# A change to a kernel

A Trainium2 kernel in raw Bass for eight cores. Each change is traced through the code before it is run; then its result is given, and at the end why.

## The inputs

From the reference program:

~~~python
D_MODEL = 2048
BATCH = 8
SEQ = 2048
DEPTH = 1
N_MEM = 256
HEAD_DIM = 128
ROPE_THETA = 500000.0
ROT_DIM = HEAD_DIM // 4
EPS = 1e-6
NEG = -1e30
DSWA_GROUPS = ((128, 1), (512, 4), (2048, 16))
DSWA_HEADS_PER_GROUP = 2
DSWA_HEADS = DSWA_HEADS_PER_GROUP * len(DSWA_GROUPS)
DSWA_WIDTH = DSWA_HEADS * HEAD_DIM
DSWA_OUT = DSWA_HEADS_PER_GROUP * HEAD_DIM
HY_WIDTH = 3 * D_MODEL // 8
HY_ORDER = 2
HY_SHORT = 3
HY_EMB = 33
HY_FILTER_HIDDEN = 64
HY_FAST_DECAY = 0.3
HY_SLOW_DECAY = 1.5
HY_TARGET = 1e-2
MEM_HEADS = 4
MEM_WIDTH = MEM_HEADS * HEAD_DIM
N_BRANCH = 3
D_FF = 256 * ((8 * D_MODEL // 3 + 255) // 256)
IN_WIDTH = 3 * DSWA_WIDTH + (HY_ORDER + 1) * HY_WIDTH + MEM_WIDTH + N_BRANCH * D_MODEL
IN_SPLITS = (DSWA_WIDTH, 2 * DSWA_WIDTH, 3 * DSWA_WIDTH,
             3 * DSWA_WIDTH + (HY_ORDER + 1) * HY_WIDTH,
             3 * DSWA_WIDTH + (HY_ORDER + 1) * HY_WIDTH + MEM_WIDTH)
F32 = jnp.float32
def setup_inputs(seed: int = 0) -> dict:
    key = jax.random.key(seed)
    ks = iter(jax.random.split(key, 48))
    def nrm(shape, scale):
        return scale * jax.random.normal(next(ks), shape, jnp.float32)
    def gain(shape):
        return 1.0 + 0.02 * jax.random.normal(next(ks), shape, jnp.float32)
    Lr = DEPTH
    Hf = HY_FILTER_HIDDEN
    return {
        'x': nrm((BATCH, SEQ, D_MODEL), 1.0),
        'mem': nrm((BATCH, N_MEM, D_MODEL), 1.0),
        'g_ff1': gain((Lr, D_MODEL)),
        'w_ff1_in': nrm((Lr, D_MODEL, 2 * D_FF), D_MODEL ** -0.5),
        'w_ff1_out': nrm((Lr, D_FF, D_MODEL), D_FF ** -0.5),
        'g_mix': gain((Lr, D_MODEL)),
        'w_in': nrm((Lr, D_MODEL, IN_WIDTH), D_MODEL ** -0.5),
        'a_gq': gain((Lr, HEAD_DIM)),
        'a_gk': gain((Lr, HEAD_DIM)),
        'hy_conv_w': nrm((Lr, HY_SHORT, (HY_ORDER + 1) * HY_WIDTH), HY_SHORT ** -0.5),
        'hy_conv_b': nrm((Lr, (HY_ORDER + 1) * HY_WIDTH), 0.02),
        'hy_f_w1': nrm((Lr, HY_EMB, Hf), HY_EMB ** -0.5),
        'hy_f_b1': nrm((Lr, Hf), 0.02),
        'hy_f_w2': nrm((Lr, Hf, Hf), Hf ** -0.5),
        'hy_f_b2': nrm((Lr, Hf), 0.02),
        'hy_f_w3': nrm((Lr, Hf, Hf), Hf ** -0.5),
        'hy_f_b3': nrm((Lr, Hf), 0.02),
        'hy_f_w4': nrm((Lr, Hf, HY_ORDER * 2 * HY_WIDTH), 0.1 * Hf ** -0.5),
        'hy_f_freq': gain((Lr, Hf)),
        'hy_bias': nrm((Lr, HY_ORDER, HY_WIDTH), 0.1),
        'g_mem': gain((Lr, D_MODEL)),
        'w_mem_kv': nrm((Lr, D_MODEL, 2 * MEM_WIDTH), D_MODEL ** -0.5),
        'm_gq': gain((Lr, HEAD_DIM)),
        'm_gk': gain((Lr, HEAD_DIM)),
        'w_br_a': nrm((Lr, DSWA_OUT, D_MODEL), DSWA_OUT ** -0.5),
        'w_br_b': nrm((Lr, HY_WIDTH, D_MODEL), HY_WIDTH ** -0.5),
        'w_br_c': nrm((Lr, MEM_WIDTH, D_MODEL), MEM_WIDTH ** -0.5),
        'w_out': nrm((Lr, D_MODEL, D_MODEL), D_MODEL ** -0.5),
        'g_ff2': gain((Lr, D_MODEL)),
        'w_ff2_in': nrm((Lr, D_MODEL, 2 * D_FF), D_MODEL ** -0.5),
        'w_ff2_out': nrm((Lr, D_FF, D_MODEL), D_FF ** -0.5),
        'g_post': gain((Lr, D_MODEL)),
    }
~~~

## The kernel

This version passes the check below. Parts that the changes do not touch are left out, as marked.

~~~python
import contextlib
import math
import numpy as np
import ml_dtypes
import concourse.bass as bass
import concourse.mybir as mybir
from concourse.bass_utils import run_bass_kernel_spmd
F32 = mybir.dt.float32
BF16 = mybir.dt.bfloat16
AF = mybir.ActivationFunctionType
ALU = mybir.AluOpType
D = 2048
S = 2048
DFF = 5632
NMEM = 256
EPS = 1e-6
INW = 11264
HYW = 768
NFFT = 4096
ENGS = ("pe", "act", "dve", "pool", "sp")
QUEUES = ("sp", "act", "pool")
BYTES = {F32: 4, BF16: 2}
class Res:
    __slots__ = ("lw", "rd", "rdd")
    def __init__(self, inherit=()):
        self.lw = None
        self.rd = {}
        self.rdd = []
        for p in inherit:
            self.note(p)
    def note(self, p):
        if p.dma:
            self.rdd.append(p)
        else:
            k = (p.lane, p.eng)
            q = self.rd.get(k)
            if q is None or q.n < p.n:
                self.rd[k] = p
    def users(self):
        u = list(self.rd.values()) + list(self.rdd)
        if self.lw is not None:
            u.append(self.lw)
        return u
class Op:
    __slots__ = ("eng", "fn", "deps", "dma", "need_inc", "sem", "val", "pre", "n", "lane", "cost", "nbytes", "left", "outs", "fin")
    def __init__(self, eng, lane, fn, dma, n, cost, nbytes):
        self.eng = eng
        self.lane = lane
        self.fn = fn
        self.dma = dma
        self.deps = []
        self.need_inc = False
# ... lines 53 to 61 left out
class Prog:
    def __init__(self, nc, stack, ndma=8):
        self.nc = nc
        self.S = ndma
        self.sem = {e: stack.enter_context(nc.semaphore("c_" + e)) for e in ENGS}
        self.dsem = {q: [stack.enter_context(nc.semaphore("d_%s%d" % (q, i))) for i in range(ndma)] for q in QUEUES}
        self.ops = []
        self.lane = "m"
    def add(self, eng, fn, r=(), w=(), dma=False, cost=100.0, nbytes=0, lane=None):
        op = Op(eng, lane or self.lane, fn, dma, len(self.ops), cost, nbytes)
        cd = {}
        dd = {}
        def dep(p):
            if p is None or p is op:
                return
            if p.dma:
                dd[id(p)] = p
            else:
                k = (p.lane, p.eng)
                q = cd.get(k)
                if q is None or q.n < p.n:
                    cd[k] = p
        for x in r:
            dep(x.lw)
        for x in w:
            dep(x.lw)
            for y in x.rd.values():
                dep(y)
            for y in x.rdd:
                dep(y)
        for x in r:
            x.note(op)
        for x in w:
            x.lw = op
            x.rd = {}
            x.rdd = []
        op.deps = list(cd.values()) + list(dd.values())
        self.ops.append(op)
        return op
    def schedule(self, prio, slack):
# ... lines 102 to 113 left out
        for x in ops:
            if x.left == 0:
                ready[x.n] = 0.0
        bw = {"sp": 200.0, "act": 200.0, "pool": 180.0}
        bwfree = {q: 0.0 for q in QUEUES}
        done = 0
        total = len(ops)
        while done < total:
            pick = None
            for e in heads:
                best = None
                fe = free[e]
                for k, lst in heads[e].items():
                    i = pos[e][k]
                    if i >= len(lst):
                        continue
                    x = lst[i]
                    t = ready.get(x.n)
                    if t is None:
                        continue
                    st = max(t, hold.get(x.n, 0.0), fe)
                    key = (st, prio.get((k, e), prio.get(k, 0)), x.n)
                    if best is None or key < best[0]:
                        best = (key, k, x, t)
                if best is not None and (pick is None or best[0][0] < pick[0][0]):
                    pick = (best[0], e, best[1], best[2], best[3])
            _, e, k, x, t = pick
            st = max(t, free[e])
            pos[e][k] += 1
            order[e].append(x)
            free[e] = st + x.cost
            if x.dma:
                b0 = max(st + x.cost, bwfree[e])
                bwfree[e] = b0 + x.nbytes / bw[e]
                x.fin = bwfree[e] + 3500.0
            else:
                x.fin = free[e] + 190.0
            done += 1
            for y in x.outs:
                y.left -= 1
                if y.left == 0:
                    ready[y.n] = max(p.fin - (190.0 if p.eng == "pe" and y.eng == "pe" else 0.0) for p in y.deps)
                    sl = slack.get((y.lane, y.eng), 0.0)
                    hold[y.n] = max([p.fin + sl * (3.0 if p.dma else 1.0) for p in y.deps if p.eng != y.eng or p.dma], default=0.0)
        self.est = max(free.values())
        return order
    def end(self, prio, slack):
        nc = self.nc
        order = self.schedule(prio, slack)
        for x in self.ops:
            x.deps = [p for p in x.deps if p.dma or x.dma or p.eng != x.eng or p.eng != "pe"]
            for p in x.deps:
                p.need_inc = True
        dcnt = {q: 0 for q in QUEUES}
        for e in ENGS:
            c = 0
            for x in order.get(e, []):
                if x.dma:
                    i = dcnt[e]
                    dcnt[e] += 1
                    x.sem = self.dsem[e][i % self.S]
                    x.val = 16 * (i // self.S + 1)
                    x.pre = (x.sem, 16 * (i // self.S)) if i >= self.S else None
                elif x.need_inc:
                    c += 1
                    x.sem = self.sem[e]
                    x.val = c
        final_dma = []
        for q in QUEUES:
            n = dcnt[q]
            for j in range(min(n, self.S)):
                i = n - 1 - j
                final_dma.append((self.dsem[q][i % self.S], 16 * (i // self.S + 1)))
        def emit(eng_name, e):
            wd = {}
            def wait(sem, val):
                if wd.get(id(sem), 0) >= val:
                    return
                wd[id(sem)] = val
                e.wait_ge(sem, val)
            for x in order.get(eng_name, []):
                need = {}
                for p in x.deps:
                    q = need.get(id(p.sem))
                    if q is None or q[1] < p.val:
                        need[id(p.sem)] = (p.sem, p.val)
                if x.pre is not None:
                    q = need.get(id(x.pre[0]))
                    if q is None or q[1] < x.pre[1]:
                        need[id(x.pre[0])] = x.pre
                for sv in need.values():
                    wait(*sv)
                ins = x.fn(e)
                if x.dma:
                    ins.then_inc(x.sem, 16)
                elif x.need_inc:
                    ins.then_inc(x.sem, 1)
            if eng_name == "sp":
                for sem, val in final_dma:
                    wait(sem, val)
        with nc.Block("main", no_gpsimd_drain=True) as block:
            @block.tensor
            def _(e):
                emit("pe", e)
            @block.scalar
            def _(e):
                emit("act", e)
            @block.vector
            def _(e):
                emit("dve", e)
            @block.gpsimd
            def _(e):
                emit("pool", e)
            @block.sync
            def _(e):
                emit("sp", e)
class Tile:
    __slots__ = ("t", "off", "size", "inherit", "res", "live")
    def __init__(self, t, off, size, inherit):
        self.t = t
        self.off = off
        self.size = size
        self.inherit = inherit
        self.res = {}
        self.live = True
    def R(self, key=0):
        r = self.res.get(key)
        if r is None:
            r = Res(self.inherit)
            self.res[key] = r
        return r
    def __getitem__(self, key):
        return self.t[key]
class Arena:
    def __init__(self, nc, base, limit):
        self.nc = nc
        self.base = base
        self.limit = limit
        self.tiles = []
        self.count = 0
    def at(self, name, off, shape, dt):
        size = BYTES[dt]
        for s_ in shape[1:]:
            size *= s_
        off = int(off)
        assert off % 32 == 0 and off + size <= self.limit, (name, off, size, self.limit)
        inherit = {}
        keep = []
        for t in self.tiles:
            if t.off < off + size and off < t.off + t.size:
                assert not t.live, (name, "over a live tile at", t.off, t.size)
                for r in t.res.values():
                    for p in r.users():
                        inherit[id(p)] = p
                for p in t.inherit:
                    inherit[id(p)] = p
                if t.off < off or t.off + t.size > off + size:
                    keep.append(t)
            else:
                keep.append(t)
        self.tiles = keep
        self.count += 1
        h = self.nc.alloc_sbuf_tensor_at("%s_v%d" % (name, self.count), list(shape), dt, offset=self.base + off)
        t = Tile(h, off, size, list(inherit.values()))
        self.tiles.append(t)
        return t
    def free(self, *ts):
        for t in ts:
            if isinstance(t, (list, tuple)):
                self.free(*t)
            else:
                t.live = False
KB = 1024
NTI = 16
class Ctx:
    pass
def TK(x, tb):
    return [x.R((tb * 4 + i, h)) for i in range(4) for h in range(2)]
def T1(x, t):
    return [x.R((t, h)) for h in range(2)]
def chunked(ap2d):
    return ap2d.rearrange("(k p) n -> p k n", p=128)
class Kern:
    def __init__(self, nc, P, A):
        self.nc = nc
        self.P = P
        self.A = A
        self.lane = "m"
        self.psf = nc.alloc_psum_tensor("psum", [128, 8, 512], F32)
        self.bank_r = [Res() for _ in range(8)]
        self.dram_r = {}
    def bank(self, b):
        return self.psf[:, b, :]
    def bankb(self, b):
        return self.psf[:, b, :].bitcast(BF16)
    def B(self, *bs):
        return [self.bank_r[b] for b in bs]
    def DR(self, *key):
        r = self.dram_r.get(key)
        if r is None:
            r = Res()
            self.dram_r[key] = r
        return r
    def mm(self, out, lhsT, rhs, start, stop, r, w, lane=None):
        n = rhs.free_size()
        c = max(n / 2.4 + 2.1, 110.0) * (4 if rhs.dtype == F32 else 1)
        self.P.add("pe", lambda e: e.matmul(out, lhsT=lhsT, rhs=rhs, start=start, stop=stop), r=r, w=w, cost=c, lane=lane or self.lane)
    def tr(self, out, in_, ident, r, w, lane=None):
        self.P.add("pe", lambda e: e.transpose(out=out, in_=in_, identity=ident), r=r, w=w, cost=116.0, lane=lane or self.lane)
    def act(self, out, in_, func, r, w, scale=None, bias=None, accum=None, lane=None):
        n = out.free_size()
        kw = {}
        c = 190.0 + 0.833 * n
        if scale is not None:
            kw["scale"] = scale
            c += 0.0 if isinstance(scale, float) else 93.0
        if bias is not None:
            kw["bias"] = bias
            c += 93.0
        if accum is not None:
            kw["accum_out"] = accum
            c += 190.0
        self.P.add("act", lambda e: e.activation(out=out, in_=in_, func=func, **kw), r=r, w=w, cost=c, lane=lane or self.lane)
    def acopy(self, out, in_, r, w, lane=None):
        self.P.add("act", lambda e: e.copy(out=out, in_=in_), r=r, w=w, cost=190.0 + 0.833 * out.free_size(), lane=lane or self.lane)
    def tt(self, eng, out, in0, in1, op, r, w, lane=None):
        n = out.free_size()
        c = n * 1.12 + 140 if eng == "dve" else max(n * 2.75 + 150, 560.0)
        self.P.add(eng, lambda e: e.tensor_tensor(out=out, in0=in0, in1=in1, op=op), r=r, w=w, cost=c, lane=lane or self.lane)
    def stt(self, out, in0, scalar, in1, op0, op1, r, w, lane=None):
        self.P.add("dve", lambda e: e.scalar_tensor_tensor(out=out, in0=in0, scalar=scalar, in1=in1, op0=op0, op1=op1), r=r, w=w,
                   cost=out.free_size() * 1.06 + 200, lane=lane or self.lane)
    def ts(self, out, in0, s1, s2, op0, op1, r, w, lane=None):
        n = out.free_size()
        if op1 is None:
            f = lambda e: e.tensor_scalar(out=out, in0=in0, scalar1=s1, scalar2=None, op0=op0)
        else:
            f = lambda e: e.tensor_scalar(out=out, in0=in0, scalar1=s1, scalar2=s2, op0=op0, op1=op1)
        self.P.add("dve", f, r=r, w=w, cost=n * 0.7 + 157, lane=lane or self.lane)
    def vcopy(self, out, in_, r, w, lane=None):
        self.P.add("dve", lambda e: e.tensor_copy(out=out, in_=in_), r=r, w=w, cost=out.free_size() * 1.04 + 157, lane=lane or self.lane)
    def load(self, out, in_, r=(), w=(), q="sp", lane=None):
        nb = out.free_size() * out.shape[0] * (BYTES[out.dtype] if q == "sp" else 4)
        self.P.add(q, lambda e: e.dma_start(out=out, in_=in_), r=r, w=w, dma=True, cost=1170.0 if q == "pool" else 370.0, nbytes=nb,
                   lane=lane or (self.lane + "l"))
    def store(self, out, in_, r=(), w=(), q="sp", lane=None):
        nb = in_.free_size() * 128 * BYTES[in_.dtype]
        self.P.add(q, lambda e: e.dma_start(out=out, in_=in_), r=r, w=w, dma=True, cost=1170.0 if q == "pool" else 370.0, nbytes=nb,
                   lane=lane or (self.lane + "s"))
def norm_rows(K, C, row, row_r, xb, sm, lane=None):
    K.act(xb.t[:], row, AF.Square, r=row_r, w=[xb.R(), sm.R()], accum=sm.t[:, 0:1], lane=lane)
    K.ts(sm.t[:, 1:2], sm.t[:, 0:1], 1.0 / D, EPS, ALU.mult, ALU.add, r=[], w=[sm.R()], lane=lane)
    K.tt("pool", sm.t[:, 2:3], sm.t[:, 1:2], C.mhalf.t[:, 0:1], ALU.pow, r=[C.mhalf.R()], w=[sm.R()], lane=lane)
def norm_scale_T(K, C, row, row_r, gb, xb, sm, dst, dst_r, t, banks, lane=None):
    K.stt(xb.t[:], row, sm.t[:, 2:3], gb.t[:], ALU.mult, ALU.mult, r=list(row_r) + [sm.R(), gb.R()], w=[xb.R()], lane=lane)
    if banks is None:
        for k in range(16):
            o = dst[:, k, t * 128:(t + 1) * 128]
            K.P.add("sp", lambda e, o=o, k=k: e.dma_start(out=o, in_=xb.t[:, k * 128:(k + 1) * 128], transpose=True), r=[xb.R()], w=[dst_r[k // 8]], dma=True,
                    cost=370.0, nbytes=32768, lane="xt")
        return
    for h in range(2):
        b = banks[h]
        pv = K.bankb(b).rearrange("p (k c) -> p k c", c=128)
        for k in range(8):
            K.tr(pv[:, k, :], xb.t[:, (h * 8 + k) * 128:(h * 8 + k + 1) * 128], C.identb.t[:], r=[xb.R(), C.identb.R()], w=K.B(b), lane="x")
        o = dst[:, h * 8:(h + 1) * 8, t * 128:(t + 1) * 128]
        if h == 0:
            K.acopy(o, pv, r=[], w=K.B(b) + [dst_r[0]], lane=lane)
        else:
            K.vcopy(o, pv, r=[], w=K.B(b) + [dst_r[1]], lane=lane)
def load_grow(K, gb, g_row):
    K.load(gb.t[:], g_row, w=[gb.R()])
def stage_norm1(K, C, x, g_row, xnT):
    A = K.A
    xs = [A.at("n_xs", o * KB, [128, D], F32) for o in (80, 88, 96, 164, 172, 180)]
    gb = A.at("n_gb", 104 * KB, [128, D], F32)
    xb = [A.at("n_xb", (112 + 4 * i) * KB, [128, D], BF16) for i in range(4)]
    for t in range(16):
        xr = xs[t % 6]
        K.load(xr.t[:], x[t * 128:(t + 1) * 128, :], w=[xr.R()])
        if t == 0:
            load_grow(K, gb, g_row)
        b = xb[t % 4]
        sm = C.sm[t % 4]
        norm_rows(K, C, xr.t[:], [xr.R()], b, sm)
        norm_scale_T(K, C, xr.t[:], [xr.R()], gb, b, sm, xnT.t, T1(xnT, t), t, (4, 5), lane="x")
    C.first = [xs[1].R()]
    A.free(xs, gb, xb)
PARTS = ((0, 16), (16, 16), (32, 12))
def stage_ffn(K, C, X0, G0, xnT, w_in, w_out, xin, xs, first_src, mid=None, norm=None, final=None):
    A = K.A
    xkey = "xs"
    gTs = {}
    def gt(jl):
        off = G0 + jl * 4 * KB
        return A.at("m_gT", off, [128, S], BF16)
    for jl in range(16):
        gTs[jl] = gt(jl)
    slots = [A.at("m_w", (128 + 16 * i) * KB, [128, 8192], BF16) for i in range(2)]
    sg = [A.at("m_sg", (160 + 2 * i) * KB, [128, 512], F32) for i in range(2)]
    xr4 = [A.at("m_xr", (164 + 2 * i) * KB, [128, 512], F32) for i in range(4)]
    cn = {"slot": 0, "pair": 0, "bank": 0, "xr": 0}
    w2r = None
    for pi, (j0, nj) in enumerate(PARTS):
        last = pi == 2
        if last:
            A.free(xr4, gTs[12], gTs[13], gTs[14], gTs[15])
            if mid is not None:
                mid()
            w2r = [A.at("m_w2r", o, [128, 12, 512], BF16) for o in (G0 + 48 * KB, 164 * KB, 176 * KB, 188 * KB)]
        def load_pair(j, split=False):
            sl = slots[cn["slot"] % 2]
            cn["slot"] += 1
            v = sl.t[:].rearrange("p (k a n) -> p k a n", k=16, a=2)
            if split:
                for jj in range(2):
                    for ab in range(2):
                        c0 = ab * DFF + (j + jj) * 128
                        K.load(v[:, :, ab, jj * 128:(jj + 1) * 128], chunked(w_in[:, c0:c0 + 128]), r=C.first, w=[sl.R((ab, jj))], q="pool")
                return sl, v
            K.load(v[:, :, 0, :], chunked(w_in[:, j * 128:(j + 2) * 128]), w=[sl.R(0), sl.R((0, 0)), sl.R((0, 1))], q="pool")
            K.load(v[:, :, 1, :], chunked(w_in[:, DFF + j * 128:DFF + (j + 2) * 128]), w=[sl.R(1), sl.R((1, 0)), sl.R((1, 1))], q="pool")
            return sl, v
        def unit(sl, v, jj, j, tb, first=False):
            b0 = (cn["pair"] % 2) * 2
            si = sg[cn["pair"] % 2]
            cn["pair"] += 1
            for ab in range(2):
                for k in range(16):
                    K.mm(K.bank(b0 + ab), v[:, k, ab, jj * 128:(jj + 1) * 128], xnT.t[:, k, tb * 512:(tb + 1) * 512], k == 0, k == 15,
                         r=[sl.R((ab, jj)) if first else sl.R(ab)] + TK(xnT, tb), w=K.B(b0 + ab))
            K.act(si.t[:], K.bank(b0), AF.Silu, r=[], w=K.B(b0) + [si.R()])
            g = gTs[j - j0]
            K.tt("dve", g.t[:, tb * 512:(tb + 1) * 512], K.bank(b0 + 1), si.t[:], ALU.mult, r=[si.R()], w=K.B(b0 + 1) + [g.R(tb)])
        j = j0
        if pi == 0:
            ps_ = [load_pair(j, True), load_pair(j + 2)]
            for tb in range(4):
                for q, (sl, v) in enumerate(ps_):
                    for jj in range(2):
                        unit(sl, v, jj, j + q * 2 + jj, tb, q == 0)
            j += 4
        while j < j0 + nj:
            sl, v = load_pair(j)
            for tb in range(4):
                for jj in range(2):
                    unit(sl, v, jj, j + jj, tb)
            j += 2
        if not last:
            for nb in range(4):
                sl = slots[cn["slot"] % 2]
                cn["slot"] += 1
                v = sl.t[:].rearrange("p (k n) -> p k n", k=16)
                K.load(v, chunked(w_out[j0 * 128:(j0 + 16) * 128, nb * 512:(nb + 1) * 512]), w=[sl.R(i) for i in (0, 1, (0, 0), (0, 1), (1, 0), (1, 1))], q="pool")
                for t in range(16):
                    src = first_src if pi == 0 else xs
                    xr = xr4[cn["xr"] % 4]
                    cn["xr"] += 1
                    rr = K.DR(xkey, t, nb)
                    K.load(xr.t[:], src[t * 128:(t + 1) * 128, nb * 512:(nb + 1) * 512], r=[rr], w=[xr.R()])
                    b = cn["bank"] % 4
                    cn["bank"] += 1
                    for k in range(16):
                        K.mm(K.bank(b), gTs[k].t[:, t * 128:(t + 1) * 128], v[:, k, :], k == 0, k == 15, r=[sl.R(0), gTs[k].R(t // 4)], w=K.B(b))
                    K.stt(xr.t[:], K.bank(b), 0.5, xr.t[:], ALU.mult, ALU.add, r=[], w=K.B(b) + [xr.R()])
                    K.store(xs[t * 128:(t + 1) * 128, nb * 512:(nb + 1) * 512], xr.t[:], r=[xr.R()], w=[rr])
        else:
            for nb in range(4):
                K.load(w2r[nb].t[:], chunked(w_out[j0 * 128:(j0 + 12) * 128, nb * 512:(nb + 1) * 512]), w=[w2r[nb].R()], q="pool", lane="ml2")
    A.free(slots, sg, xnT)
    rows = [A.at("m_row", (128 + 8 * i) * KB, [128, D], F32) for i in range(2)]
    gb = A.at("m_gb", 144 * KB, [128, D], F32)
    xb = [A.at("m_xb", o, [128, D], BF16) for o in (160 * KB, G0 + 60 * KB)]
    g_row = norm[0] if norm is not None else final[0]
    load_grow(K, gb, g_row)
    hT = None
    if norm is not None:
        hT = A.at("hT", X0, [128, 16, S], BF16)
    else:
        ot = [A.at("m_ot", X0 + 8 * i * KB, [128, D], F32) for i in range(2)]
    for t in range(16):
        row = rows[t % 2]
        K.load(row.t[:], xs[t * 128:(t + 1) * 128, :], r=[K.DR(xkey, t, nb) for nb in range(4)], w=[row.R()])
        for nb in range(4):
            for k in range(12):
                K.mm(K.bank(nb), gTs[k].t[:, t * 128:(t + 1) * 128], w2r[nb].t[:, k, :], k == 0, k == 11, r=[w2r[nb].R(), gTs[k].R(t // 4)], w=K.B(nb))
            K.stt(row.t[:, nb * 512:(nb + 1) * 512], K.bank(nb), 0.5, row.t[:, nb * 512:(nb + 1) * 512], ALU.mult, ALU.add, r=[], w=K.B(nb) + [row.R()])
        sm = C.sm[t % 4]
        b = xb[t % 2]
        norm_rows(K, C, row.t[:], [row.R()], b, sm, lane="x")
        if norm is not None:
            K.store(xs[t * 128:(t + 1) * 128, :], row.t[:], r=[row.R()], w=[K.DR(xkey, t, nb) for nb in range(4)])
            norm_scale_T(K, C, row.t[:], [row.R()], gb, b, sm, hT.t, T1(hT, t), t, None, lane="x")
        else:
            o = ot[t % 2]
            K.stt(o.t[:], row.t[:], sm.t[:, 2:3], gb.t[:], ALU.mult, ALU.mult, r=[row.R(), sm.R(), gb.R()], w=[o.R()], lane="x")
            K.store(final[1][t * 128:(t + 1) * 128, :], o.t[:], r=[o.R()])
    A.free(rows, gb, xb, w2r, [gTs[i] for i in range(12)])
    return hT
GROUPS = ((1, 2048), (4, 512), (16, 128))
SCALE = 1.0 / math.sqrt(128.0)
def stage_qkvm(K, C, hT, w_in, T, slots):
    A = K.A
    cosT = A.at("w_cos", 80 * KB, [128, S], F32)
    sinT = A.at("w_sin", 88 * KB, [128, S], F32)
    base = 96 * KB
    sq = [A.at("w_sq", base + i * KB, [128, 512], BF16) for i in range(2)]
    qb = [A.at("w_qb", base + (2 + i) * KB, [128, 512], BF16) for i in range(2)]
    qo = [A.at("w_qo", base + (4 + i) * KB, [128, 512], BF16) for i in range(2)]
    rstd = [A.at("w_rstd", base + (6 + 2 * i) * KB, [128, 512], F32) for i in range(2)]
    u1 = [A.at("w_u1", base + (10 + 2 * i) * KB, [128, 512], F32) for i in range(3)]
    u2 = [A.at("w_u2", base + (16 + 2 * i) * KB, [128, 512], F32) for i in range(2)]
    vs = [A.at("w_vs", base + 20 * KB + 512 * i, [128, 256], BF16) for i in range(4)]
    K.load(cosT.t[:], T.cosT, w=[cosT.R()])
    K.load(sinT.t[:], T.sinT, w=[sinT.R()])
    n = 0
    nv = 0
    for pi in (0, 1, 2, 3, 4, 5, 18, 19, 6, 7, 8):
        sl = slots[C.nslot % 3]
        C.nslot += 1
        K.load(sl.t[:], chunked(w_in[:, pi * 256:(pi + 1) * 256]), w=[sl.R()], q="pool")
        if 6 <= pi < 9:
            g = pi - 6
            d, L = GROUPS[g]
            nt = L // 128
            for i in range(16):
                r_, mt = i // nt, i % nt
                st = r_ + d * mt * 128
                b = C.nbank % 3
                C.nbank += 1
                for k in range(16):
                    K.mm(K.bank(b)[:, 0:256], hT.t[:, k, st:st + d * 127 + 1:d], sl.t[:, k, :], k == 0, k == 15,
                         r=[sl.R()] + [x_ for q in range(16) for x_ in T1(hT, q)], w=K.B(b))
                v = vs[nv % 4]
                nv += 1
                K.acopy(v.t[:], K.bank(b)[:, 0:256], r=[], w=K.B(b) + [v.R()])
                K.store(T.va_d[g, i], v.t[:], r=[v.R()], w=[K.DR("va", g, i)])
            continue
        for jj in range(2):
            j = pi * 2 + jj
            for tb in range(4):
# ... lines 556 to 568 left out
                else:
                    K.act(sq[s2].t[:], K.bank(b), AF.Square, r=[], w=K.B(b) + [sq[s2].R()])
                    K.act(u1[s3].t[:], K.bank(b), AF.Copy, r=[C.cols.R()], w=K.B(b) + [u1[s3].R()], scale=T.mq_col)
                K.mm(K.bank(3), C.onesb.t[:], sq[s2].t[:], True, True, r=[sq[s2].R(), C.onesb.R()], w=K.B(3), lane="x")
                K.act(rstd[s2].t[:], K.bank(3), AF.Ln, r=[C.epsc.R()], w=K.B(3) + [rstd[s2].R()], scale=1.0 / 128, bias=C.epsc.t[:, 0:1], lane="x")
                K.act(rstd[s2].t[:], rstd[s2].t[:], AF.Exp, r=[], w=[rstd[s2].R()], scale=-0.5, lane="x")
                if j < 12:
                    K.mm(K.bank(4), C.Rm.t[:], qb[s2].t[:], True, True, r=[qb[s2].R(), C.Rm.R()], w=K.B(4), lane="x")
                    K.tt("dve", u2[s2].t[:], K.bank(4), sinT.t[:, ts_], ALU.mult, r=[sinT.R()], w=K.B(4) + [u2[s2].R()], lane="x")
                    K.tt("dve", u1[s3].t[:], u1[s3].t[:], u2[s2].t[:], ALU.add, r=[u2[s2].R()], w=[u1[s3].R()], lane="x")
# ... lines 579 to 584 left out
def stream_memkv(K, C, mem, g_row, w_kv):
    A = K.A
    K.lane = "b"
    memT = A.at("k_memT", 172 * KB, [128, 16, NMEM], BF16)
    xs = A.at("k_xs", 180 * KB, [128, D], F32)
    gb = A.at("k_gb", 188 * KB, [128, D], F32)
    xb = A.at("k_xb", 196 * KB, [128, D], BF16)
    load_grow(K, gb, g_row)
    for t in range(2):
        K.load(xs.t[:], mem[t * 128:(t + 1) * 128, :], w=[xs.R()])
        sm = C.smb
        norm_rows(K, C, xs.t[:], [xs.R()], xb, sm)
        K.stt(xb.t[:], xs.t[:], sm.t[:, 2:3], gb.t[:], ALU.mult, ALU.mult, r=[xs.R(), sm.R(), gb.R()], w=[xb.R()])
        for h in range(2):
            b = 5
            pv = K.bankb(b).rearrange("p (k c) -> p k c", c=128)
            for k in range(8):
                K.tr(pv[:, k, :], xb.t[:, (h * 8 + k) * 128:(h * 8 + k + 1) * 128], C.identb.t[:], r=[xb.R(), C.identb.R()], w=K.B(b))
            K.acopy(memT.t[:, h * 8:(h + 1) * 8, t * 128:(t + 1) * 128], pv, r=[], w=K.B(b) + [memT.R()])
    A.free(xs, gb, xb)
    wk = A.at("k_wk", 180 * KB, [128, 16, 512], BF16)
    K.load(wk.t[:], chunked(w_kv[:, 0:512]), w=[wk.R()], q="pool")
    sq = A.at("k_sq", 196 * KB, [128, 256], BF16)
    rstd = A.at("k_rstd", 197 * KB, [128, 256], F32)
    for h in range(4):
        for k in range(16):
            K.mm(K.bank(5)[:, 0:256], wk.t[:, k, h * 128:(h + 1) * 128], memT.t[:, k, :], k == 0, k == 15, r=[wk.R(), memT.R()], w=K.B(5))
        K.act(sq.t[:], K.bank(5)[:, 0:256], AF.Square, r=[], w=K.B(5) + [sq.R()])
        K.mm(K.bank(6)[:, 0:256], C.onesb.t[:], sq.t[:], True, True, r=[sq.R(), C.onesb.R()], w=K.B(6))
        K.act(rstd.t[:], K.bank(6)[:, 0:256], AF.Ln, r=[C.epsc.R()], w=K.B(6) + [rstd.R()], scale=1.0 / 128, bias=C.epsc.t[:, 0:1])
        K.act(rstd.t[:], rstd.t[:], AF.Exp, r=[], w=[rstd.R()], scale=-0.5)
        K.stt(C.kmT.t[:, h, :], K.bank(5)[:, 0:256], C.mk_col, rstd.t[:], ALU.mult, ALU.mult, r=[rstd.R(), C.cols.R()], w=K.B(5) + [C.kmT.R()])
    K.load(wk.t[:], chunked(w_kv[:, 512:1024]), w=[wk.R()], q="pool")
    for mt in range(2):
        b = 5 + mt
        for k in range(16):
            K.mm(K.bank(b), memT.t[:, k, mt * 128:(mt + 1) * 128], wk.t[:, k, :], k == 0, k == 15, r=[wk.R(), memT.R()], w=K.B(b))
        K.acopy(C.vm.t[:, mt, :], K.bank(b), r=[], w=K.B(b) + [C.vm.R()])
    A.free(memT, wk, sq, rstd)
    K.lane = "m"
def stage_u(K, C, hT, w_in, T, slots):
    A = K.A
# ... lines 627 to 630 left out
    for i in range(2):
        K.P.add("pool", lambda e, i=i: e.memset(ub[i].t[:], 0.0), w=[ub[i].R()], cost=1900.0, lane="m")
    nu = 0
    ntr = 0
    for cp in range(3):
        for part in range(3):
# ... lines 637 to 640 left out
            for jj in range(2):
# ... lines 642 to 645 left out
                for tb in range(4):
                    b = C.nbank % 3
                    C.nbank += 1
                    for k in range(16):
                        K.mm(K.bank(b), sl.t[:, k, jj * 128:(jj + 1) * 128], hT.t[:, k, tb * 512:(tb + 1) * 512], k == 0, k == 15, r=[sl.R()] + TK(hT, tb), w=K.B(b))
                    K.acopy(u.t[:, :, 1 + tb * 128:1 + (tb + 1) * 128], K.bank(b).rearrange("p (m q) -> p q m", q=4), r=[], w=K.B(b) + [u.R()])
                w0, w1, w2 = (T.cw[:, jh, i:i + 1] for i in range(3))
                rr = [u.R(), C.cols.R()]
# ... lines 654 to 659 left out
                if part == 0:
                    K.acopy(ucb.t[:], c.t[:], r=[c.R()], w=[ucb.R()])
                    o = ut[ntr % 2]
                    ntr += 1
                    for h in range(2):
                        pv = K.bankb(3).rearrange("p (k c) -> p k c", c=128)
                        for k in range(8):
                            q = h * 8 + k
                            K.tr(pv[:, k, :], ucb.t[:, q // 4, (q % 4) * 128:(q % 4 + 1) * 128], C.identb.t[:], r=[ucb.R(), C.identb.R()], w=K.B(3), lane="x")
                        K.acopy(o.t[:, h * 8:(h + 1) * 8, :], pv, r=[], w=K.B(3) + [o.R()], lane="x")
                    K.store(T.utm_d[jh], o.t[:].rearrange("p a c -> p (a c)"), r=[o.R()], w=[K.DR("utm", jh)])
    A.free(ub, uc, ucb, ut)
def stream_attn_a(K, C, T, ym):
    A = K.A
    K.lane = "b"
# ... lines 675 to 678 left out
    E = [A.at("a_E", 141 * KB + i * 512, [128, 256], BF16) for i in range(3)]
# ... lines 680 to 683 left out
    for hh in range(2):
        K.P.add("pool", lambda e: e.memset(acc.t[:].rearrange("p a n -> p (a n)"), 0.0), w=[acc.R()], cost=3600.0, lane="b")
        for g in range(3):
            d, L = GROUPS[g]
# ... lines 688 to 693 left out
            N = len(its)
            LAG = 2
            def geom(it):
                r_, kt = its[it]
                qlo = max(0, 128 * kt - 64)
                qhi = min(L, 128 * kt + 192)
                mo = qlo - (128 * kt - 64)
                ks = slice(r_ + d * 128 * kt, r_ + d * (128 * kt + 127) + 1, d)
                qs = slice(r_ + d * qlo, r_ + d * (qhi - 1) + 1, d)
                return r_ * nt + kt, qhi - qlo, mo, ks, qs
            for it in range(N + LAG):
                if it < N:
                    i, nq, mo, ks, qs = geom(it)
                    b3 = it % 3
                    sb_ = 4 + it % 2
                    K.mm(K.bank(sb_)[:, 0:nq], kT.t[:, ks], qT.t[:, qs], True, True, r=[kT.R(), qT.R()], w=K.B(sb_))
                    K.act(E[b3].t[:, 0:nq], K.bank(sb_)[:, 0:nq], AF.Exp, r=[], w=K.B(sb_) + [E[b3].R()], scale=SCALE)
                    K.tt("pool", Em[b3].t[:, 0:nq], E[b3].t[:, 0:nq], mask.t[:, mo:mo + nq], ALU.mult, r=[E[b3].R(), mask.R()], w=[Em[b3].R()])
                jt = it - LAG
                if jt >= 0:
                    i, nq, mo, ks, qs = geom(jt)
                    b3 = jt % 3
                    ob = 6 + jt % 2
                    K.mm(K.bank(ob)[:, 0:nq], vv.t[:, i, hh * 128:(hh + 1) * 128], Em[b3].t[:, 0:nq], True, True, r=[vv.R(), Em[b3].R()], w=K.B(ob))
                    K.mm(K.bank(ob)[:, 256:256 + nq], C.onesb.t[:], Em[b3].t[:, 0:nq], True, True, r=[Em[b3].R(), C.onesb.R()], w=K.B(ob))
                    K.tt("dve", acc.t[:, :, qs], acc.t[:, :, qs], K.bank(ob).rearrange("p (a n) -> p a n", a=2)[:, :, 0:nq], ALU.add, r=[], w=K.B(ob) + [acc.R()])
        K.act(acc.t[:, 1, :], acc.t[:, 1, :], AF.Ln, r=[], w=[acc.R()])
# ... lines 721 to 723 left out
    K.lane = "m"
def stream_attn_c(K, C, T, ym):
    A = K.A
    K.lane = "b"
    qT = [A.at("c_q", (125 + 4 * i) * KB, [128, S], BF16) for i in range(2)]
    E = [A.at("c_E", (133 + 2 * i) * KB, [128, 2, 512], BF16) for i in range(2)]
    rd = [A.at("c_rd", (137 + 2 * i) * KB, [128, 512], F32) for i in range(2)]
    its = [(h, tb) for h in range(4) for tb in range(4)]
    for it, (h, tb) in enumerate(its):
# ... lines 733 to 737 left out
        for mt in range(2):
            K.mm(K.bank(4 + mt), C.kmT.t[:, h, mt * 128:(mt + 1) * 128], q.t[:, ts_], True, True, r=[C.kmT.R(), q.R()], w=K.B(4 + mt))
            K.act(E[b].t[:, mt, :], K.bank(4 + mt), AF.Exp, r=[], w=K.B(4 + mt) + [E[b].R()], scale=SCALE)
        for mt in range(2):
# ... lines 742 to 749 left out
    K.lane = "m"
MAGIC = 12582912.0
def stream_filter(K, C, T):
    A = K.A
    P = K.P
    K.lane = "b"
# ... lines 756 to 765 left out
    for tb in range(4):
# ... lines 767 to 769 left out
        for li in range(3):
            dst = (h1, h2, None)[li]
            K.mm(K.bank(6)[0:64, :], ws[li].t[0:kk, :], src.t[0:kk, :], True, True, r=[ws[li].R(), src.R()], w=K.B(6))
            K.ts(v.t[:], K.bank(6)[0:64, :], T.f_b[0:64, li:li + 1], T.f_freq[0:64, 0:1], ALU.add, ALU.mult, r=[C.fcols.R()], w=K.B(6) + [v.R()])
            K.ts(tm.t[:], v.t[:], 1.0 / (2 * math.pi), MAGIC, ALU.mult, ALU.add, r=[v.R()], w=[tm.R()])
# ... lines 775 to 790 left out
    for o in range(2):
        for cc in range(6):
# ... lines 793 to 796 left out
            for p in range(4):
                K.load(dec.t[:], T.dec[cc, p], w=[dec.R()])
                for mc in range(4):
                    s0 = 512 * mc + p
                    K.mm(K.bank(6 + mc // 2)[:, (mc % 2) * 256:(mc % 2) * 256 + 256], hh.t[0:64, s0:s0 + 509:4], w.t[:], True, True,
                         r=[hh.R(), w.R()], w=K.B(6 + mc // 2))
                pv = K.psf[:, 6:8, :].rearrange("p b (a d c) -> p (b a) d c", a=2, d=2)
                tav = ta.t[:].rearrange("p (a c) -> p a c", c=128)
                tbv = tb_.t[:].rearrange("p (a c) -> p a c", c=128)
                K.acopy(tav, pv[:, :, 1, :], r=[], w=K.B(6, 7) + [ta.R()])
                for di, op in ((0, ALU.add), (1, ALU.subtract)):
                    K.tt("dve", tbv, pv[:, :, 0, :], tav, op, r=[ta.R()], w=K.B(6, 7) + [tb_.R()])
                    K.tt("dve", kk_.t[:, p * 4:(p + 1) * 4, di * 128:(di + 1) * 128], tbv,
                         dec.t[:].rearrange("p (a c) -> p a c", c=128), ALU.mult, r=[tb_.R(), dec.R()], w=[kk_.R()])
            for fc in range(4):
                for p in (2, 3, 0, 1):
# ... lines 813 to 820 left out
                    for (b, c0, ri, kc, n) in jobs:
                        for mc in range(4):
                            K.mm(K.bank(b)[:, c0:c0 + n], m.t[:, mc, ri, :], kk_.t[:, p * 4 + mc, kc:kc + n], mc == 0, mc == 3,
                                 r=[m.R(), kk_.R()], w=K.B(b))
                v2 = lambda ap: ap.rearrange("p (a c) -> p a c", c=128)
                w1, w3s = v2(K.bank(5)), v2(ta.t[:])
                b0, b2s = v2(K.bank(7)[:, 0:256]), ko.t[:, 0:2, :]
                s02, d02 = v2(tb_.t[:, 0:256]), v2(tb_.t[:, 256:512])
                s13, d13 = v2(dec.t[:, 0:256]), v2(dec.t[:, 256:512])
                K.acopy(ta.t[:], K.bank(6), r=[], w=K.B(6) + [ta.R()])
                K.acopy(b2s, v2(K.bank(7)[:, 256:512]), r=[], w=K.B(7) + [ko.R()])
                K.tt("dve", s02, b0, b2s, ALU.add, r=[ko.R()], w=K.B(7) + [tb_.R()])
                K.tt("dve", d02, b0, b2s, ALU.subtract, r=[ko.R()], w=K.B(7) + [tb_.R()])
# ... lines 834 to 839 left out
    K.lane = "m"
    return [hh, kk_, mats, w4, dec, ta, tb_, ko]
def stream_hyena(K, C, T):
    A = K.A
    K.lane = "b"
# ... lines 845 to 847 left out
    G = A.at("d_g", 126 * KB, [128, 4, 4, 2, 256], BF16)
    cn = {"r": 0, "k": 0}
    def mat(src):
        m = ring[cn["r"] % 6]
        cn["r"] += 1
        K.load(m.t[:], src, w=[m.R()])
        return m
    def swap(ap):
        return ap[:, ::-1, :]
    def forward(g, o, ut):
        t1 = A.at("d_t1", 106 * KB, [128, 8, 256], F32)
        t2 = A.at("d_t2", 114 * KB, [128, 4, 256], F32)
        U = A.at("d_u", 118 * KB, [128, 8, 256], F32)
        for fc in range(4):
# ... lines 862 to 871 left out
            for q in range(2):
                bv = K.bank(4 + q).rearrange("p (a c) -> p a c", c=256)
                cv = t2.t[:, 2 * q:2 * q + 2, :]
                K.acopy(cv, K.bank(6 + q).rearrange("p (a c) -> p a c", c=256), r=[], w=K.B(6 + q) + [t2.R(q)])
                K.tt("dve", sd[:, 2 * q:2 * q + 2, :], bv, cv, ALU.add, r=[t2.R(q)], w=K.B(4 + q) + [t1.R()])
                K.tt("dve", sd[:, 4 + 2 * q:6 + 2 * q, :], bv, cv, ALU.subtract, r=[t2.R(q)], w=K.B(4 + q) + [t1.R()])
# ... lines 878 to 903 left out
    def inverse(g, o, ut, yb):
# ... lines 905 to 907 left out
        for p in range(4):
# ... lines 909 to 919 left out
            for ci in range(2):
# ... lines 921 to 932 left out
                if o == 0:
                    K.acopy(b.t[:], z.t[:], r=[z.R()], w=[b.R()])
                    K.store(T.z1_d[cc, p], z.t[:], r=[z.R()], w=[K.DR("z1", cc, p)])
                    def fin(b=b, p=p, ci=ci, bk=bb + ci):
                        pv = K.bankb(bk)[:, 0:512].rearrange("p (k c) -> p k c", c=128)
                        for mc in range(4):
                            K.tr(pv[:, mc, :], b.t[:, mc * 128:(mc + 1) * 128], C.identb.t[:], r=[b.R(), C.identb.R()], w=K.B(bk))
                        K.acopy(ut.t[:, p * 4:(p + 1) * 4, ci * 128:(ci + 1) * 128], pv, r=[], w=K.B(bk) + [ut.R()])
                    late.append(fin)
                else:
                    K.acopy(yb[ci].t[:, p:p + 2045:4], z.t[:], r=[z.R()], w=[yb[ci].R()])
        for f in late:
            f()
# ... lines 946 to 960 left out
    K.lane = "m"
    return [ring, kt, zr, G]
GATE0 = 5120
def gate_mms(K, hT, sl, jj, tb, b):
    for k in range(16):
        K.mm(K.bank(b), sl.t[:, k, jj * 128:(jj + 1) * 128], hT.t[:, k, tb * 512:(tb + 1) * 512], k == 0, k == 15, r=[sl.R()] + TK(hT, tb), w=K.B(b))
def stage_pass1(K, C, hT, w_in, w_brs, T, slots, ym, bchunks):
    A = K.A
# ... lines 969 to 1021 left out
def stage_merge_b(K, C, hT, mg, w_in, w_brs, T, slots, border):
    A = K.A
# ... lines 1024 to 1057 left out
def stage_out_proj(K, C, mg, w_o, xs, g_row, w0):
    A = K.A
# ... lines 1060 to 1074 left out
    gb = A.at("r_gb", 194 * KB, [128, D], F32)
    xb = [A.at("r_xb", (48 + 4 * i) * KB, [128, D], BF16) for i in range(2)]
    load_grow(K, gb, g_row)
    for t in range(16):
# ... lines 1079 to 1087 left out
        sm = C.sm[t % 4]
        norm_rows(K, C, row.t[:], [row.R()], xb[t % 2], sm, lane="x")
        K.store(xs[t * 128:(t + 1) * 128, :], row.t[:], r=[row.R()], w=dr)
        norm_scale_T(K, C, row.t[:], [row.R()], gb, xb[t % 2], sm, mg.t, T1(mg, t), t, None, lane="x")
    A.free(rows, gb, xb, w1)
NCOL = 88
PRIO = {("x", "pe"): 0, ("m", "pe"): 1, ("b", "pe"): 0.5, "x": 0, "m": 1, "b": 2, "ms": 0, "ml": 1, "ml2": 1, "bs": 2, "bl": 2, "xs": 0, "xl": 0}
SLACK = {("b", "pe"): 900.0, ("x", "pe"): 500.0, ("m", "dve"): 600.0, ("m", "act"): 300.0}
def build_program():
    nc = bass.Bass("TRN2", target_bir_lowering=False)
    T = Ctx()
    C = Ctx()
    def inp(name, shape, dt=F32):
        return nc.dram_tensor(name, list(shape), dt, kind="ExternalInput").ap()
    def scr(name, shape, dt=F32):
        return nc.dram_tensor(name, list(shape), dt).ap()
# ... lines 1104 to 1135 left out
    out = nc.dram_tensor("out", [S, D], F32, kind="ExternalOutput").ap()
# ... lines 1137 to 1147 left out
    with contextlib.ExitStack() as st:
        P = Prog(nc, st)
        off = [16512]
        def per(name, shape, dt):
            size = BYTES[dt]
            for s_ in shape[1:]:
                size *= s_
            h = nc.alloc_sbuf_tensor_at(name, list(shape), dt, offset=off[0])
            t = Tile(h, off[0], size, [])
            off[0] += -(-size // 32) * 32
            return t
# ... lines 1159 to 1169 left out
        A = Arena(nc, off[0], 229344 - off[0])
# ... lines 1171 to 1173 left out
        K = Kern(nc, P, A)
# ... lines 1175 to 1177 left out
        K.load(C.Rm.t[:], Rm_d, w=[C.Rm.R()])
        P.add("dve", lambda e: e.memset(C.onesb.t[:], 1.0), w=[C.onesb.R()])
        P.add("dve", lambda e: e.memset(C.epsc.t[:], EPS), w=[C.epsc.R()])
        P.add("dve", lambda e: e.memset(C.mhalf.t[:], -0.5), w=[C.mhalf.R()])
        P.add("act", lambda e: e.activation(out=C.smb.t[:, 3:4], in_=C.epsc.t[:, 0:1], func=AF.Silu), r=[C.epsc.R()], w=[C.smb.R()], cost=1500.0)
        cols = C.cols.t
        T.gq_col = cols[:, 0:1]
# ... lines 1185 to 1192 left out
        def row(g):
            return g[0:1, :].broadcast_to([128, D])
# ... lines 1195 to 1219 left out
_CONSTS = {}
def host_consts():
# ... lines 1222 to 1260 left out
    M = np.stack([np.cos(th), -np.sin(th)], axis=0).reshape(2, 4, 128, 4, 128, 4)
# ... lines 1262 to 1281 left out
BIG = ("g_ff1", "g_mix", "g_ff2", "g_post", "g_mem", "w_ff1_in", "w_ff1_out", "w_ff2_in", "w_ff2_out", "w_in", "w_mem_kv", "w_br_a", "w_br_b",
       "w_br_c", "w_out", "hy_f_w1", "hy_f_w2", "hy_f_w3", "hy_f_w4")
def make_in_map(inputs, b):
    m = dict(host_consts())
    m.update(layout_small(inputs))
    m["x"] = np.ascontiguousarray(inputs["x"][b])
    m["mem"] = np.ascontiguousarray(inputs["mem"][b])
    for k in BIG:
        v = np.asarray(inputs[k])
        m[k] = np.ascontiguousarray(v[0]) if v.ndim == 3 else np.ascontiguousarray(v)
    return m
def kernel(**inputs):
    inputs = {k: np.asarray(v) for k, v in inputs.items()}
    nc = build_program()
    in_maps = [make_in_map(inputs, b) for b in range(8)]
    res = run_bass_kernel_spmd(nc, in_maps, core_ids=list(range(8)))
    return np.stack([np.asarray(r["out"], dtype=np.float32) for r in res.results], axis=0)
~~~

## The check

Each version is built for the chip and then run in the instruction-level simulator with its race detector on. The run must end, and the outputs must be finite and agree with the reference within bounds. A version can fail by a data race, a semaphore race, a deadlock, NaN or inf, wrong values, a read of memory that it has not written, or a refusal by the build. The simulator fills memory that was never written with NaN and refuses most reads of bytes that still belong to an earlier tile.

## Change 1, to the kernel above

~~~diff
--- before.py
+++ after.py
@@ -288,9 +288,9 @@
 class Ctx:
     pass
 def TK(x, tb):
-    return [x.R((tb * 4 + i, h)) for i in range(4) for h in range(2)]
+    return [x.R((tb * 4 + i, k)) for i in range(4) for k in range(16)]
 def T1(x, t):
-    return [x.R((t, h)) for h in range(2)]
+    return [x.R((t, k)) for k in range(16)]
 def chunked(ap2d):
     return ap2d.rearrange("(k p) n -> p k n", p=128)
 class Kern:
@@ -369,7 +369,7 @@
     if banks is None:
         for k in range(16):
             o = dst[:, k, t * 128:(t + 1) * 128]
-            K.P.add("sp", lambda e, o=o, k=k: e.dma_start(out=o, in_=xb.t[:, k * 128:(k + 1) * 128], transpose=True), r=[xb.R()], w=[dst_r[k // 8]], dma=True,
+            K.P.add("sp", lambda e, o=o, k=k: e.dma_start(out=o, in_=xb.t[:, k * 128:(k + 1) * 128], transpose=True), r=[xb.R()], w=[dst_r[k]], dma=True,
                     cost=370.0, nbytes=32768, lane="xt")
         return
     for h in range(2):
@@ -379,9 +379,9 @@
             K.tr(pv[:, k, :], xb.t[:, (h * 8 + k) * 128:(h * 8 + k + 1) * 128], C.identb.t[:], r=[xb.R(), C.identb.R()], w=K.B(b), lane="x")
         o = dst[:, h * 8:(h + 1) * 8, t * 128:(t + 1) * 128]
         if h == 0:
-            K.acopy(o, pv, r=[], w=K.B(b) + [dst_r[0]], lane=lane)
+            K.acopy(o, pv, r=[], w=K.B(b) + dst_r[:8], lane=lane)
         else:
-            K.vcopy(o, pv, r=[], w=K.B(b) + [dst_r[1]], lane=lane)
+            K.vcopy(o, pv, r=[], w=K.B(b) + dst_r[8:], lane=lane)
 def load_grow(K, gb, g_row):
     K.load(gb.t[:], g_row, w=[gb.R()])
 def stage_norm1(K, C, x, g_row, xnT):
~~~

### Trace

1. The hunks, in order.
 - `TK(x, tb)`: from 4×2 = 8 resources to 4×16 = 64, keys `(tb*4+i, k)`.
 - `T1(x, t)`: from 2 resources to 16, keys `(t, k)`.
 - DMA transpose in `norm_scale_T`: `w=[dst_r[k // 8]]` becomes `w=[dst_r[k]]`. No address, shape or queue changes.
 - `acopy` / `vcopy` of the PE path: one resource each becomes `dst_r[:8]` and `dst_r[8:]`.
 Tiles concerned: `xnT`, `hT`, `mg`. The semaphores are the eight `d_sp*` and the engine counters.

2. Indexing. Printed callers pass `T1(xnT, t)`, `T1(hT, t)`, `T1(mg, t)`, each a list of 16. `dst_r[15]` exists, and `K.B(b) + dst_r[:8]` is list plus list. Closed.

3. PE path, t=0. `acopy` writes `dst[:, 0:8, 0:128]` under keys (0,0)..(0,7); `vcopy` writes 8:16 under (0,8)..(0,15). Key k names chunk k exactly. `unit` with tb=0 reads `TK(xnT, 0)`, 64 keys for t=0..3. For each, `dep(x.lw)` reaches the two copies. `cd` keeps the highest `n` per (lane, engine), and that lane runs in order on its engine, so the t=3 copy covers t=0..2. At t=15, `TK(xnT, 3)` does the same for 12..15.

4. DMA path, old ordering. k=0..7 shared a resource, so transpose k waited for k-1; 8..15 formed a second chain. A reader needed only the tails. Now `dep(x.lw)` finds no previous transpose for the same (t,k). Does a reader miss any of the sixteen? It lists all 16 keys, and `dd[id(p)] = p` keeps every DMA instead of compressing it. For tb=0, 64 DMAs enter `deps`.

5. Semaphores. SP DMA i takes `dsem[i % 8]` with value 16*(i//8+1), and i≥8 first waits `(x.sem, 16*(i//8))`. If a run began at i=0, k=0..7 would take sems 0..7 at value 16, and k=8 would wait for sem0≥16 before taking 32; k=15 gets sem7 at 32. Could two in-flight DMAs fill one count? No: `pre` holds each reuse until its predecessor has its full 16. `emit` takes the maximum per semaphore, so 64 DMAs fold to at most eight waits, each maximum implying the earlier ones. Skipping values already waited for is sound because counts only rise.

6. Concurrent transposes. Outputs are `dst[:, k, t*128:(t+1)*128]`: 256 bytes per partition, at k*4096 + t*256 bytes, pairwise disjoint. Inputs are slices of `xb`, only read. The Trainium skill's DMA page warns of corruption between transposes of two streams, and counts those issued from SP as one stream. Printed transposes all go to `"sp"`. The old code also left k=7 and k=8 unchained. No new cross-stream pair.

7. Reuse of `xb`. Each transpose carries `r=[xb.R()]`, and `rdd` retains all 16. The next Square into that buffer (t+2) has `w=[xb.R(), sm.R()]` and waits for every one. Their completion no longer rides on a chain, but neither was it relied on here.

8. Inherited memory. `hT` is placed over freed `xnT`. `R(key)` builds `Res(self.inherit)` for each fresh key, so (t,2)..(t,15) carry the old users too, and the first writer waits for them. `Arena.at` collects all `t.res.values()`, so later tiles over `hT` see all the new writers.

9. `mg` in `stage_out_proj`. Its matmul lines are left out, as are merge writes. The visible chain for the new writes is row, Square/stt into `xb`, then transpose. Second-FFN readers use TK over all 16 keys. How the omitted lines name keys cannot be settled; nothing printed spells a two-way key for these tiles.

10. Ordering cycle? `schedule` appends an op only after its dependencies are in `ready`, lane "xt" keeps its order, and `pre` points backward on the same queue. Fewer edges and more backward waits cannot form a cycle. Allocation and operands are unchanged; no capacity or legality question arises.

11. Weighing. The riskiest access is a PE read of `hT` while transposes k=0..14 no longer finish in a chain. It is closed by `TK`'s `for k in range(16)` together with `dd[id(p)] = p`. The remaining risk is a hand-written key in omitted code. The forecast is that the version passes.

Verdict before the run: it passes the check (chance of passing: 91 in 100).

### Result

The version passed the check.

## Why change 1 passed

A near version failed with a data race:

~~~text
RaceCondition: Single-core race (core 0)
READ(hT_v73_129) without proper synchronization with prior op WRITE(hT_v73_129) that updates d_sp4 to 1712, but this READ only waited on d_sp4 >= 1696. The prior op is SDMA packets on HWDGE queue of SP (qSPDynamicHW) engines 0,1,2,3,4,5,6,7,8,9,10,11,12,13,14,15 (#852 on engine 0).
Prior Instruction I-47725 :  SP DmaTransposeAnt out=[dt.bfloat16@hT_v73_129_set+6016:[[32768, 128], [1, 128]]] in=[dt.bfloat16@m_xb_v72_128_set+256:[[2048, 128], [1, 128]]] tile_src_rows=16 tile_src_cols=128  update:S[d_sp4]+=16
[cut]
~~~

From that version to this one:

~~~diff
--- before.py
+++ after.py
@@ -289,5 +289,5 @@
     pass
 def TK(x, tb):
-    return [x.R((tb * 4 + i, h)) for i in range(4) for h in range(2)]
+    return [x.R((tb * 4 + i, k)) for i in range(4) for k in range(16)]
 def T1(x, t):
     return [x.R((t, k)) for k in range(16)]
~~~

The change renames the resources that order writes of the transposed activations against their readers, so writers and readers must use the same keys. A transpose now marks only `dst_r[k]`. It passes because `TK` lists `for k in range(16)`, and `add` keeps every DMA in `dd[id(p)] = p`.

The near version already had `T1` with 16 keys, but `TK` with `for h in range(2)`. A matmul reader through `TK` then named only (t,0) and (t,1), so chunks 2 to 15 had no wait of their own. The message fits. Its output starts at `hT_v73_129_set+6016`, and 6016 = 2·2048 + 15·128, which is chunk k=2, t=15. Its input offset 256 = 2·128 agrees. The write raises `d_sp4` to 1712, and the reader waited for 1696, one increment of 16 short. Chunk 2 is the first key that the short list omits.

In the original kernel `w=[dst_r[k // 8]]` chained k=0 to 7 and k=8 to 15, so two keys covered all sixteen writes.

The deciding rule is in the code: among accesses to one tile, `add` orders only those that name a common `Res`. The Trainium skill's DMA page adds that DMAs on one queue are not ordered and that the completion semaphore orders them.

The trace in hindsight. The forecast was right. Step 4 decided it: it asked whether a reader misses any of the sixteen, and closed that with the 16 keys and `dd[id(p)] = p`. Step 11 named the same lines, and the near run broke exactly there.

The recount holds: 64 keys per `TK`, and k=15 on the eighth semaphore at 32 if a run starts at i=0.

Step 8's placement of `hT` over `xnT` and step 9's second-FFN readers rest on left-out lines of `build_program`. Step 9 also left open how omitted stages name keys; the pass settles that for the simulator only. The transposes in flight together that step 6 weighed were not run on a chip.

To carry over. When one dependency key is split into several, and a chain of writes thereby disappears, check that every reader's key list grows with the writer's list, since waiting on a subset may no longer cover the rest.
